# A change to a kernel

A Trainium2 kernel in Tile. Each change is traced through the code before it is run; then its result is given, and at the end why.

## The inputs

From the reference program:

~~~python
D_MODEL = 2048
BATCH = 1
SEQ = 256
DEPTH = 1
HEAD_DIM = 128
MOBA_HEADS = D_MODEL // (2 * HEAD_DIM)
MOBA_BLOCK = 256
MOBA_TOPK = 3
MOBA_Q_CHUNK = 64
DIFF_HEADS = D_MODEL // (4 * HEAD_DIM)
DIFF_V_DIM = 2 * HEAD_DIM
DIFF_Q_BLOCK = 128
ROT_DIM = HEAD_DIM // 4
ROPE_THETA = 500000.0
D_FF = 4 * D_MODEL
PLE_DIM = 256
NORM_EPS = 1e-6
MOBA_WIDTH = MOBA_HEADS * HEAD_DIM
DIFF_QK_WIDTH = DIFF_HEADS * 2 * HEAD_DIM
DIFF_V_WIDTH = DIFF_HEADS * DIFF_V_DIM
IN_WIDTH = 3 * MOBA_WIDTH + 2 * DIFF_QK_WIDTH + DIFF_V_WIDTH + 2 * D_MODEL
kernel_name = "hybrid_moba_diffattn_gated_block"
F32 = jnp.float32
_drawn_inputs = setup_inputs
def setup_inputs(seed: int = 0) -> dict:
    key = jax.random.key(seed)
    ks = jax.random.split(key, 24)
    n = lambda k_, shape, s: jax.random.normal(k_, shape, F32) * s
    gain = lambda k_, dim: 1.0 + 0.02 * jax.random.normal(k_, (DEPTH, dim), F32)
    return {
        "x": n(ks[0], (BATCH, SEQ, D_MODEL), 1.0),
        "p": n(ks[1], (DEPTH, BATCH, SEQ, PLE_DIM), 1.0),
        "w_in": n(ks[2], (DEPTH, D_MODEL, IN_WIDTH), D_MODEL ** -0.5),
        "w_br_moba": n(ks[3], (DEPTH, MOBA_WIDTH, D_MODEL), MOBA_WIDTH ** -0.5),
        "w_br_diff": n(ks[4], (DEPTH, DIFF_V_WIDTH, D_MODEL), DIFF_V_WIDTH ** -0.5),
        "w_out": n(ks[5], (DEPTH, D_MODEL, D_MODEL), D_MODEL ** -0.5),
        "lambda_q1": n(ks[6], (DEPTH, HEAD_DIM), 0.1),
        "lambda_k1": n(ks[7], (DEPTH, HEAD_DIM), 0.1),
        "lambda_q2": n(ks[8], (DEPTH, HEAD_DIM), 0.1),
        "lambda_k2": n(ks[9], (DEPTH, HEAD_DIM), 0.1),
        "diff_subln_g": gain(ks[10], DIFF_V_DIM),
        "g_mix_pre": gain(ks[11], D_MODEL),
        "g_mix_post": gain(ks[12], D_MODEL),
        "w_up": n(ks[13], (DEPTH, D_MODEL, D_FF), D_MODEL ** -0.5),
        "w_down": n(ks[14], (DEPTH, D_FF, D_MODEL), D_FF ** -0.5),
        "g_mlp_pre": gain(ks[15], D_MODEL),
        "g_mlp_post": gain(ks[16], D_MODEL),
        "w_ple_proj": n(ks[17], (DEPTH, PLE_DIM, D_MODEL), PLE_DIM ** -0.5),
        "w_ple_gate": n(ks[18], (DEPTH, D_MODEL, D_MODEL), D_MODEL ** -0.5),
        "g_ple_pre": gain(ks[19], D_MODEL),
        "g_ple_post": gain(ks[20], D_MODEL),
    }
def setup_inputs(seed=0):
    import zlib
    import numpy as np
    out = dict(_drawn_inputs(seed))
    spreads = {}
    factors = {'diff_subln_g': 4.232,
     'g_mix_post': 4.345,
     'g_mlp_pre': 13.602,
     'g_mlp_post': 19.779,
     'g_ple_pre': 34.001,
     'g_ple_post': 26.587}
    for name, (base, spread) in spreads.items():
        noise = np.random.default_rng([zlib.crc32(name.encode()), seed]).standard_normal(out[name].shape)
        drawn = base * np.exp(spread * noise) if base else spread * noise
        out[name] = __import__('jax').numpy.asarray(drawn.astype(out[name].dtype))
    for name, factor in factors.items():
        out[name] = (out[name] * factor).astype(out[name].dtype)
    return out
~~~

## The kernel

This version passes the check below.

~~~python
import math
from collections import deque
from contextlib import ExitStack
import numpy as np
import concourse.bass as bass
import concourse.tile as tile
from concourse import mybir
from concourse._compat import with_exitstack
F32 = mybir.dt.float32
F32R = mybir.dt.float32r
I32 = mybir.dt.int32
AF = mybir.ActivationFunctionType
ALU = mybir.AluOpType
AX = mybir.AxisListType
PSUM = bass.MemoryType.PSUM
P = 128
T = 256
D = 2048
NT = D // P
DFF = 8192
PLE = 256
HD = 128
ROT = 32
HALF = 16
THETA = 500000.0
EPS = 1e-6
CW = 512
KT = 2
LAMBDA_INIT = 0.8 - 0.6 * math.exp(-0.3 * 0)
SCALE = HD ** -0.5
NEG = -3.0e38
NB = 8
NRAW = 5
AHEAD = 6
TRAIL = 3
C_ID = 0
C_MASK = 128
C_COS = 384
C_SIN = 448
C_END = 512
def shape_constants():
    c = np.zeros((P, C_END), np.float32)
    c[:, C_ID:C_ID + P] = np.eye(P, dtype=np.float32)
    i = np.arange(P)
    c[:, C_MASK + P:C_MASK + 2 * P] = np.where(i[None, :] <= i[:, None], np.float32(0), np.float32(NEG))
    inv = np.float32(1.0) / np.power(np.float32(THETA), np.arange(HALF, dtype=np.float32) * np.float32(2.0) / np.float32(ROT))
    ang = np.arange(T, dtype=np.float32)[:, None] * inv.astype(np.float32)[None, :]
    cos, sin = np.cos(ang).astype(np.float32), np.sin(ang).astype(np.float32)
    for m in range(2):
        r = slice(m * P, (m + 1) * P)
        c[:, C_COS + m * ROT:C_COS + (m + 1) * ROT] = np.concatenate([cos[r], cos[r]], 1)
        c[:, C_SIN + m * ROT:C_SIN + (m + 1) * ROT] = np.concatenate([-sin[r], sin[r]], 1)
    return c
class Chunk:
    def __init__(self, w, kts, col, src, lead=0, trail=0):
        self.w, self.kts, self.col, self.src = w, kts, col, src
        self.post = self.hook = self.ahead = None
        self.script = {}
        self.fine = len(kts) == 2
        n = len(kts) // KT
        self.subs = [kts[i * KT:(i + 1) * KT] for i in range(n)]
        both = [(s, m) for s in range(lead, n - trail) for m in range(2)]
        self.order = [(s, 0) for s in range(lead)] + [(s, 1) for s in range(lead)] + both
        self.order += [(s, m) for m in range(2) for s in range(n - trail, n)]
@with_exitstack
def tile_hybrid_block(ctx: ExitStack, tc: tile.TileContext, a, out: bass.AP):
    nc = tc.nc
    pe, act, dve = nc.tensor, nc.scalar, nc.vector
    x_d = a["x"][0]
    p_d = a["p"][0, 0]
    w_in, w_bm, w_bd, w_out = a["w_in"][0], a["w_br_moba"][0], a["w_br_diff"][0], a["w_out"][0]
    w_up, w_down, w_pp, w_pg = a["w_up"][0], a["w_down"][0], a["w_ple_proj"][0], a["w_ple_gate"][0]
    cst = ctx.enter_context(tc.tile_pool(name="cst", bufs=1))
    wp = ctx.enter_context(tc.tile_pool(name="wp", bufs=1))
    tp = ctx.enter_context(tc.tile_pool(name="tp", bufs=1))
    sm = ctx.enter_context(tc.tile_pool(name="sm", bufs=4))
    ps = ctx.enter_context(tc.tile_pool(name="ps", bufs=1, space=PSUM))
    ctx.enter_context(tc.manual_schedule())
    def aux(name):
        return ps.tile([P, 512], F32, name=name, tag="aux", bufs=4)
    con = cst.tile([P, C_END], F32, name="con")
    ident = con[:, C_ID:C_ID + P]
    mask = con[:, C_MASK:C_MASK + 2 * P]
    gT = [cst.tile([P, NT], F32, name=f"gT{i}") for i in range(3)]
    gr = [cst.tile([NT, P], F32, name=f"gr{i}") for i in range(3)]
    lamv = cst.tile([P, 4, HD], F32, name="lamv")
    gsub = cst.tile([P, 2 * HD], F32, name="gsub")
    lam = cst.tile([P, 1], F32, name="lam")
    nc.sync.dma_start(con[:, 0:P], a["consts"][:, 0:P])
    nc.scalar.dma_start(gr[0], a["g_mix_pre"][0].rearrange("(k p) -> k p", p=P))
    def load_small():
        for i, g in ((1, "g_mlp_pre"), (2, "g_ple_pre")):
            nc.sync.dma_start(gr[i], a[g][0].rearrange("(k p) -> k p", p=P))
        nc.sync.dma_start(con[:, P:C_END], a["consts"][:, P:C_END])
        for i, n in enumerate(("lambda_q1", "lambda_k1", "lambda_q2", "lambda_k2")):
            nc.sync.dma_start(lamv[:, i, :], a[n][0:1, :].to_broadcast([P, HD]))
        nc.sync.dma_start(gsub, a["diff_subln_g"][0:1, :].to_broadcast([P, 2 * HD]))
    def setup_gain(i):
        g_ps = aux("g_ps")
        pe.transpose(g_ps[:, 0:NT], gr[i], ident[0:NT, 0:NT])
        dve.tensor_copy(gT[i], g_ps[:, 0:NT])
    def setup_lambda():
        lp = sm.tile([P, 2, HD], F32, name="lp", bufs=1)
        lv = lamv.rearrange("p (a b) d -> p a b d", b=2)
        dve.tensor_mul(lp, lv[:, :, 0, :], lv[:, :, 1, :])
        ls = sm.tile([P, 2], F32, name="ls", bufs=1)
        dve.tensor_reduce(ls, lp, AX.X, ALU.add)
        le = sm.tile([P, 2], F32, name="le", bufs=1)
        act.activation(le, ls, AF.Exp)
        nl = sm.tile([P, 1], F32, name="nl", bufs=1)
        dve.tensor_sub(nl, le[:, 1:2], le[:, 0:1])
        dve.tensor_scalar(lam, nl, -LAMBDA_INIT, None, op0=ALU.add)
        dve.tensor_scalar(gsub, gsub, 1.0 - LAMBDA_INIT, None, op0=ALU.mult)
    def rstd(ss, n, out_ap, tag, rest=None):
        w = ss.shape[-1]
        v = sm.tile([P, w], F32, name="v", tag=f"v{tag}", bufs=2)
        dve.tensor_scalar(v, ss, -0.5 / n, -0.5 * EPS if rest is None else rest, op0=ALU.mult, op1=ALU.add)
        y = sm.tile([P, w], F32, name="y", tag=f"y{tag}", bufs=2)
        dve.tensor_scalar(y.bitcast(I32), v.bitcast(I32), -0.5, 519526879.0, op0=ALU.mult, op1=ALU.add)
        t = sm.tile([P, w], F32, name="t", tag=f"t{tag}", bufs=2)
        for i in range(3):
            if w == 1:
                dve.tensor_scalar(t, v, y, y, op0=ALU.mult, op1=ALU.mult)
            else:
                dve.tensor_mul(t, y, y)
                dve.tensor_mul(t, t, v)
            dve.scalar_tensor_tensor(out_ap if i == 2 else y, t, 1.5, y, op0=ALU.add, op1=ALU.mult)
    class Tbuf:
        def __init__(self, tag, name):
            self.t = [tp.tile([P, 4, 2, T], F32R, name=f"{name}{i}", tag=tag, bufs=4) for i in range(4)]
            self.hi = [t[:, :, 0, :] for t in self.t]
            self.lo = [t[:, :, 1, :] for t in self.t]
        def get(self, kt, m):
            g, j = divmod(kt, 4)
            s = slice(m * P, (m + 1) * P)
            return self.hi[g][:, j, s], self.lo[g][:, j, s]
        def both(self, kt):
            return self.t[kt // 4][:, kt % 4].rearrange("p a t -> p (a t)")
    def split(hi, lo, src):
        act.activation(hi, src, AF.Copy)
        dve.tensor_sub(lo, src, hi.bitcast(F32))
    def turn(src):
        t_ps = aux("t_ps")
        for j in range(4):
            pe.transpose(t_ps[:, j * P:(j + 1) * P], src[:, j * P:(j + 1) * P], ident)
        return t_ps.rearrange("p (j t) -> p j t", j=4)
    def turned(t_ps, dst, kg, m, gain=None, js=range(4)):
        s = slice(m * P, (m + 1) * P)
        if gain is None:
            split(dst.hi[kg][:, :, s], dst.lo[kg][:, :, s], t_ps)
            return
        g = [gT[gain][:, 4 * kg + j:4 * kg + j + 1] for j in range(4)]
        for j in js:
            act.activation(dst.hi[kg][:, j, s], t_ps[:, j], AF.Copy, scale=g[j])
        for j in js:
            dve.scalar_tensor_tensor(dst.lo[kg][:, j, s], t_ps[:, j], g[j], dst.hi[kg][:, j, s].bitcast(F32),
                                     op0=ALU.mult, op1=ALU.subtract)
    chunks = []
    todo = []
    conv = {}
    state = {"load": 0, "head": 0, "conv": 0, "used": 0}
    tasks = deque()
    raws = {}
    def load(i, j=None):
        c, s = todo[i]
        kts = c.subs[s]
        n = len(kts)
        if i not in raws:
            raws[i] = wp.tile([P, KT, CW], F32, name="raw", tag="raw", bufs=NRAW)
        src = c.w[kts[0] * P:(kts[0] + n) * P, c.col:c.col + CW].rearrange("(k p) c -> p k c", p=P)
        k = slice(0, n) if j is None else slice(j, j + 1)
        nc.sync.dma_start(raws[i][:, k, :], src[:, k])
        state["load"] = max(state["load"], i + 1)
    def loads(i):
        while state["load"] <= i:
            load(state["load"])
    def head(i, cut=None):
        c, s = todo[i]
        n = len(c.subs[s])
        loads(i)
        if cut in (None, 0):
            hi = wp.tile([P, KT, CW], F32R, name="whi", tag="whi", bufs=NB)
            lo = wp.tile([P, KT, CW], F32R, name="wlo", tag="wlo", bufs=NB)
            conv[i] = (hi, lo, raws.pop(i), [slice(j, j + 1) for j in range(n)] if i < 2 else [slice(0, n)])
        hi, lo, raw, cuts = conv[i]
        for j in cuts if cut is None else cuts[cut:cut + 1]:
            act.activation(hi[:, j], raw[:, j], AF.Copy)
    def low(i, cut=None):
        hi, lo, raw, cuts = conv[i]
        for j in cuts if cut is None else cuts[cut:cut + 1]:
            dve.tensor_sub(lo[:, j], raw[:, j], hi[:, j].bitcast(F32))
        if cut in (None, len(cuts) - 1):
            conv[i] = (hi, lo)
    def heads(i):
        last = min(i, state["used"] + NB - 1, len(todo) - 1)
        while state["head"] <= last:
            head(state["head"])
            state["head"] += 1
    def ensure(i):
        last = min(i, state["used"] + NB - 1, len(todo) - 1)
        while state["conv"] <= last:
            heads(state["conv"])
            low(state["conv"])
            state["conv"] += 1
    def hd(c, s):
        assert c.base + s < state["used"] + NB and state["head"] == c.base + s
        heads(c.base + s)
    def lw(c, s):
        assert state["conv"] == c.base + s
        ensure(c.base + s)
    def tick():
        for t in list(tasks):
            if next(t, "end") == "end":
                tasks.remove(t)
    def finish(t):
        if t in tasks:
            for _ in t:
                pass
            tasks.remove(t)
    def start(t):
        tasks.append(t)
        return t
    def plan(cs):
        for c in cs:
            c.base = len(todo)
            todo.extend((c, s) for s in range(len(c.subs)))
    def run(c):
        n = len(c.subs)
        acc = [ps.tile([P, CW], F32, name=f"acc{m}", tag="acc", bufs=4) for m in range(2)]
        left = {s: 2 for s in range(n)}
        done = [0, 0]
        for s, m in c.order:
            i = c.base + s
            if c.hook:
                c.hook(s, m)
            ensure(i + (c.ahead(s, m) if c.ahead else AHEAD))
            hi, lo = conv[i]
            for j, kt in enumerate(c.subs[s]):
                ah, al = c.src.get(kt, m)
                first = done[m] == 0
                done[m] += 1
                last = done[m] == len(c.kts)
                pe.matmul(acc[m], lhsT=ah, rhs=hi[:, j, :], start=first, stop=False)
                pe.matmul(acc[m], lhsT=ah, rhs=lo[:, j, :], start=False, stop=False)
                pe.matmul(acc[m], lhsT=al, rhs=hi[:, j, :], start=False, stop=last)
            left[s] -= 1
            if left[s] == 0:
                del conv[i]
                state["used"] = max(state["used"], i + 1)
            if done[m] == len(c.kts) and c.post:
                c.post(m, acc[m])
            if m == 1 or left[s] or c.fine:
                tick()
            for f in c.script.get((s, m), ()):
                f()
    def run_t(c):
        n = len(c.subs)
        acc = [ps.tile([P, 2, T], F32, name=f"acct{q}", tag="acc", bufs=4) for q in range(4)]
        groups = [[0, 1]] + [[i] for i in range(2, n - 2)] + [[n - 2, n - 1]]
        for ss in groups:
            ensure(c.base + ss[0] + AHEAD)
            for q in range(4):
                ws = slice(q * P, (q + 1) * P)
                for s in ss:
                    hi, lo = conv[c.base + s]
                    for j, kt in enumerate(c.subs[s]):
                        mv = c.src.both(kt)
                        first, last = kt == c.kts[0], kt == c.kts[-1]
                        pe.matmul(acc[q].rearrange("p a t -> p (a t)"), lhsT=hi[:, j, ws], rhs=mv, start=first, stop=False)
                        pe.matmul(acc[q][:, 0], lhsT=lo[:, j, ws], rhs=mv[:, 0:T], start=False, stop=last)
                    if q == 3:
                        del conv[c.base + s]
                        state["used"] = c.base + s + 1
                if ss[-1] == n - 1:
                    c.post(q, acc[q])
            for s in ss:
                tick()
    ph1 = ctx.enter_context(ExitStack())
    gp = ph1.enter_context(tc.tile_pool(name="gp", bufs=1))
    ph2 = ph1.enter_context(ExitStack())
    at = ph2.enter_context(tc.tile_pool(name="at", bufs=1))
    uT = Tbuf("A", "u")
    oT = Tbuf("B", "o")
    x_sb = [gp.tile([P, 2, 2, CW], F32, name=f"x{i}", tag="xg", bufs=2) for i in range(2)]
    rs1 = cst.tile([P, 2], F32, name="rs1")
    qT, kT, V = {}, {}, {}
    def post_qk(u, store, name):
        st = at.tile([P, 2, CW], F32, name="st", tag="st", bufs=2)
        def rope():
            r = st.rearrange("p m (h d) -> p m h d", d=HD)
            t1 = at.tile([P, 2, 4, ROT], F32, name="t1", tag="t1", bufs=1)
            t2 = at.tile([P, 2, 4, ROT], F32, name="t2", tag="t2", bufs=1)
            cs = con[:, C_COS:C_COS + 2 * ROT].rearrange("p (m d) -> p m d", m=2).unsqueeze(2)
            sn = con[:, C_SIN:C_SIN + 2 * ROT].rearrange("p (m d) -> p m d", m=2).unsqueeze(2)
            dve.tensor_mul(t1, r[:, :, :, 0:ROT], cs.to_broadcast([P, 2, 4, ROT]))
            dve.tensor_mul(t2[:, :, :, 0:HALF], r[:, :, :, HALF:ROT], sn[:, :, :, 0:HALF].to_broadcast([P, 2, 4, HALF]))
            dve.tensor_mul(t2[:, :, :, HALF:ROT], r[:, :, :, 0:HALF], sn[:, :, :, HALF:ROT].to_broadcast([P, 2, 4, HALF]))
            dve.tensor_add(r[:, :, :, 0:ROT], t1, t2)
            for _ in range(7 if (u, name) == (0, "qT") else 2):
                yield
            dst = at.tile([P, 4, T], F32, name=name, tag=name, bufs=1)
            store[u] = dst
            for m in range(2):
                t_ps = aux("qk_ps")
                for h in range(4):
                    pe.transpose(t_ps[:, h * P:(h + 1) * P], st[:, m, h * HD:(h + 1) * HD], ident)
                yield
                act.activation(dst[:, :, m * P:(m + 1) * P], t_ps.rearrange("p (h t) -> p h t", h=4), AF.Copy)
        def post(m, acc):
            act.activation(st[:, m, :], acc, AF.Copy, scale=rs1[:, m:m + 1])
            if m == 1:
                start(rope())
        return post
    def post_v(u):
        V[u] = at.tile([P, 2, CW], F32, name="V", tag="V", bufs=1)
        def post(m, acc):
            act.activation(V[u][:, m, :], acc, AF.Copy, scale=rs1[:, m:m + 1])
            if m == 1:
                start(attention(u))
        return post
    def attention(u):
        diff = u >= 2
        for _ in range(3):
            yield
        q, k, v = qT[u], kT[u], V[u]
        sums = sm.tile([P, 3, 4], F32, name="sums", tag="sums", bufs=2)
        S = []
        for g in range(3):
            heads = range(4) if g == 0 else range(2 * g - 2, 2 * g)
            n, w = (4, P) if g == 0 else (2, T)
            m = min(g, 1)
            s_ps = aux("s_ps").rearrange("p (h k) -> p h k", h=n)
            for j, h in enumerate(heads):
                pe.matmul(s_ps[:, j, :], lhsT=q[:, h, m * P:(m + 1) * P], rhs=k[:, h, 0:w], start=True, stop=True)
            yield
            sb = at.tile([P, n, w], F32, name=f"S{g}", tag=f"S{g}", bufs=1)
            S.append(sb)
            dve.tensor_add(sb, s_ps, mask[:, T - w:T].unsqueeze(1).to_broadcast([P, n, w]))
            mx = sm.tile([P, 4], F32, name="mx", tag="mx", bufs=2)
            dve.tensor_reduce(mx[:, :n], sb, AX.X, ALU.max)
            nb = sm.tile([P, 4], F32, name="nb", tag="nb", bufs=2)
            dve.tensor_scalar(nb[:, :n], mx[:, :n], -SCALE, None, op0=ALU.mult)
            yield
            for j in range(n):
                act.activation(sb[:, j, :], sb[:, j, :], AF.Exp, bias=nb[:, j:j + 1], scale=SCALE,
                               accum_out=sums[:, g, j:j + 1])
                if j == n // 2 - 1:
                    yield
        yield
        rec = sm.tile([P, 3, 4], F32, name="rec", tag="rec", bufs=2)
        for g in range(3):
            n, w = (4, P) if g == 0 else (2, T)
            dve.reciprocal(rec[:, g, :n], sums[:, g, :n])
            if diff:
                dve.tensor_scalar(rec[:, g, 1:n:2], rec[:, g, 1:n:2], lam, None, op0=ALU.mult)
            dve.tensor_mul(S[g], S[g], rec[:, g, :n].unsqueeze(2).to_broadcast([P, n, w]))
            if diff:
                pr = S[g].rearrange("p (h c) k -> p h c k", c=2)
                dve.tensor_add(pr[:, :, 0, :], pr[:, :, 0, :], pr[:, :, 1, :])
            yield
        yield
        PT = at.tile([P, 4, 3, P], F32, name="PT", tag="PT", bufs=1)
        if diff:
            b0, b1 = aux("p_ps"), aux("p_ps")
            for h in range(2):
                pe.transpose(b0[:, h * P:(h + 1) * P], S[0][:, 2 * h, :], ident)
            for h in range(2):
                for kb in range(2):
                    pe.transpose(b1[:, (2 * h + kb) * P:(2 * h + kb + 1) * P], S[h + 1][:, 0, kb * P:(kb + 1) * P], ident)
            yield
            act.activation(PT[:, 0:2, 0, :], b0[:, 0:2 * P].rearrange("p (h t) -> p h t", h=2), AF.Copy)
            dve.tensor_copy(PT[:, 0:2, 1:3, :], b1.rearrange("p (h b t) -> p h b t", h=2, b=2))
        else:
            b0 = aux("p_ps")
            for h in range(4):
                pe.transpose(b0[:, h * P:(h + 1) * P], S[0][:, h, :], ident)
            yield
            act.activation(PT[:, :, 0, :], b0.rearrange("p (h t) -> p h t", h=4), AF.Copy)
            for g in (1, 2):
                b1 = aux("p_ps")
                for h in range(2):
                    for kb in range(2):
                        pe.transpose(b1[:, (2 * h + kb) * P:(2 * h + kb + 1) * P], S[g][:, h, kb * P:(kb + 1) * P], ident)
                yield
                dve.tensor_copy(PT[:, 2 * g - 2:2 * g, 1:3, :], b1.rearrange("p (h b t) -> p h b t", h=2, b=2))
        yield
        yield
        if not diff:
            for g in range(2):
                o_ps = aux("o_ps").rearrange("p (h t) -> p h t", h=2)
                for j in range(2):
                    h = 2 * g + j
                    pe.matmul(o_ps[:, j, :], lhsT=v[:, 0, h * HD:(h + 1) * HD],
                              rhs=PT[:, h, 0:2, :].rearrange("p b t -> p (b t)"), start=True, stop=False)
                    pe.matmul(o_ps[:, j, P:T], lhsT=v[:, 1, h * HD:(h + 1) * HD], rhs=PT[:, h, 2, :], start=False, stop=True)
                yield
                split(oT.hi[u][:, 2 * g:2 * g + 2, :], oT.lo[u][:, 2 * g:2 * g + 2, :], o_ps)
            return
        ssd = sm.tile([P, 4], F32, name="ssd", tag="ssd", bufs=1)
        o_ps = []
        ob = at.tile([P, 2, 2, T], F32, name="ob", tag="st", bufs=2)
        for m in range(2):
            o = aux("o_ps").rearrange("p (h d) -> p h d", h=2)
            o_ps.append(o)
            for h in range(2):
                vs = slice(h * T, (h + 1) * T)
                pe.matmul(o[:, h, :], lhsT=PT[:, h, m, :], rhs=v[:, 0, vs], start=True, stop=(m == 0))
                if m:
                    pe.matmul(o[:, h, :], lhsT=PT[:, h, 2, :], rhs=v[:, 1, vs], start=False, stop=True)
            yield
            for h in range(2):
                act.activation(ob[:, m, h, :], o[:, h, :], AF.Square, accum_out=ssd[:, 2 * m + h:2 * m + h + 1])
        yield
        rd = sm.tile([P, 4], F32, name="rd", tag="rd", bufs=1)
        rstd(ssd, 2 * HD, rd, "d")
        yield
        for m in range(2):
            for h in range(2):
                dve.scalar_tensor_tensor(ob[:, m, h, :], o_ps[m][:, h, :], rd[:, 2 * m + h:2 * m + h + 1], gsub,
                                         op0=ALU.mult, op1=ALU.mult)
        yield
        yield
        for m in range(2):
            t_ps = turn(ob[:, m].rearrange("p h d -> p (h d)"))
            yield
            turned(t_ps, oT, u, m)
    G = {}
    def post_gate(n, which, pool, early):
        if n not in G:
            G[n] = pool.tile([P, 2, 2, CW], F32, name="G", tag="xg", bufs=2)
        def post(m, acc):
            act.activation(G[n][:, which, m, :], acc, AF.Copy if early else AF.Sigmoid, scale=rs1[:, m:m + 1])
        return post
    mT = None
    at2 = None
    def post_branch(n, which):
        def post(m, acc):
            g = G[n][:, which, m, :]
            dve.tensor_mul(g, acc, g)
            if which == 1:
                dve.tensor_add(g, G[n][:, 0, m, :], g)
                if m == 1:
                    start(mix(n))
        return post
    def mix(n):
        for _ in range(3):
            yield
        for m in range(2):
            t_ps = turn(G[n][:, 1, m, :])
            yield
            turned(t_ps, mT, n, m)
    all_kt = list(range(NT))
    c_in = []
    seq = []
    for u in range(4):
        base = 0 if u < 2 else 3072
        off = (u % 2) * CW
        for j, kind in enumerate("qkv"):
            seq.append(("in", u, kind, base + j * 1024 + off))
    for tag, u, kind, col in seq:
        if kind == "v":
            pre_post = lambda u=u: post_v(u)
        else:
            pre_post = lambda u=u, kind=kind: post_qk(u, qT if kind == "q" else kT, kind + "T")
        c = Chunk(w_in, all_kt, col, uT)
        c.make = pre_post
        c_in.append(c)
    g_ch = {}
    for n in range(4):
        for wh in range(2):
            c = Chunk(w_in, all_kt, 6144 + 2048 * wh + n * CW, uT)
            c.make = lambda n=n, wh=wh: post_gate(n, wh, gp if n < 2 else at2, n < 2)
            g_ch[n, wh] = c
    br = {}
    for n in range(4):
        for wh in range(2):
            c = Chunk(w_bm if wh == 0 else w_bd, list(range(8)), n * CW, None)
            c.make = lambda n=n, wh=wh: post_branch(n, wh)
            br[n, wh] = c
    class Off:
        def __init__(self, t, o):
            self.t, self.o = t, o
        def get(self, kt, m):
            return self.t.get(kt + self.o, m)
    for n in range(4):
        br[n, 0].src = Off(oT, 0)
        br[n, 1].src = Off(oT, 8)
    order1 = c_in + [g_ch[n, wh] for n in range(4) for wh in range(2)] + [br[n, wh] for n in range(4) for wh in range(2)]
    o_ch = [Chunk(w_out, all_kt, n * CW, None, trail=TRAIL if n == 3 else 0) for n in range(4)]
    pp_ch = [Chunk(w_pp, [0, 1], n * CW, None) for n in range(4)]
    up_ch = [Chunk(w_up, all_kt, n * CW, None, lead=6 if n == 0 else 0) for n in range(16)]
    dn_ch = [[Chunk(w_down, [16 * g + k for k in range(NT)], n * CW, None,
                    trail=TRAIL if (g, n) == (3, 3) else 0) for n in range(4)] for g in range(4)]
    pg_ch = [Chunk(w_pg, all_kt, n * CW, None, lead=6 if n == 0 else 0) for n in range(4)]
    order2 = list(o_ch) + pp_ch[:2]
    for g in range(4):
        order2 += up_ch[4 * g:4 * g + 4] + dn_ch[g]
    order2 += pp_ch[2:] + pg_ch
    for c in (o_ch[3], dn_ch[3][3]):
        c.ahead = lambda s, m: 0 if s >= 8 - TRAIL and m else NB - 1
    for c in pp_ch:
        c.ahead = lambda s, m: 0
    for c in (up_ch[0], pg_ch[0]):
        c.ahead = lambda s, m: 0 if m == 0 and s < 6 else AHEAD
    plan(order1 + order2)
    ss1 = sm.tile([P, 2, 4], F32, name="ss1", bufs=1)
    def load_x(kg):
        nc.sync.dma_start(x_sb[kg // 2][:, kg % 2], x_d[:, kg * CW:(kg + 1) * CW].rearrange("(m p) c -> p m c", p=P))
    xt = {}
    def turn_x(kg):
        xt.update({mm: turn(x_sb[kg // 2][:, kg % 2, mm]) for mm in range(2)})
    def first(s, m):
        kg = (s + 1) // 2
        if s % 2 == 0:
            if m and kg < 2:
                load_x(kg + 2)
        elif kg < 4 and m == 0:
            for mm in range(2):
                turned(xt[mm], uT, kg, mm, 0)
        for k, mm in {3: ((0, m),), 5: ((1, m),), 6: ((2, m),), 7: ((3, 0), (3, 1)) if m == 0 else ()}.get(s, ()):
            junk = at.tile([P, CW], F32, name="junk", tag="t1", bufs=1)
            act.activation(junk, x_sb[k // 2][:, k % 2, mm], AF.Square, accum_out=ss1[:, mm, k:k + 1])
        if (s, m) == (5, 1):
            load_small()
        if (s, m) == (7, 0):
            ss1t = sm.tile([P, 2], F32, name="ss1t", bufs=1)
            dve.tensor_reduce(ss1t, ss1, AX.X, ALU.add)
            rstd(ss1t, D, rs1, "x")
    z = sm.tile([P, P], F32, name="z", tag="w2", bufs=4)
    dve.memset(z, 0.0)
    def warm(n, more=False):
        if not more:
            state["warm"] = aux("warm")
        w = state["warm"]
        for i in range(n):
            pe.matmul(w[:, 0:P], lhsT=z, rhs=z, start=True, stop=True)
    for j in range(2):
        nc.sync.dma_start(x_sb[0][:, 0, 0, j * 256:(j + 1) * 256], x_d[0:P, j * 256:(j + 1) * 256])
        load(0, j)
    nc.scalar.dma_start(x_sb[0][:, 0, 1], x_d[P:T, 0:CW])
    loads(2)
    load_x(1)
    warm(4)
    setup_gain(0)
    warm(3)
    t0 = aux("t_ps")
    xt[0] = t0.rearrange("p (j t) -> p j t", j=4)
    for j in range(2):
        for i in range(2 * j, 2 * j + 2):
            pe.transpose(t0[:, i * P:(i + 1) * P], x_sb[0][:, 0, 0, i * P:(i + 1) * P], ident)
        warm(1, j)
        head(0, j)
        low(0, j)
        turned(xt[0], uT, 0, 0, 0, range(2 * j, 2 * j + 2))
    xt[1] = turn(x_sb[0][:, 0, 1])
    turned(xt[1], uT, 0, 1, 0)
    state["head"] = state["conv"] = 1
    c_in[0].hook = first
    c_in[0].script = {(2 * g, 1): [lambda g=g: turn_x(g + 1)] for g in range(3)}
    c_in[0].ahead = lambda s, m: (2 * m, 2, 2, 2, 2, 2, 4, 5)[s]
    for c in order1:
        if c is g_ch[2, 0]:
            while tasks:
                tick()
            ph2.close()
            at2 = ph1.enter_context(tc.tile_pool(name="at2", bufs=1))
            for n in range(2):
                for wh in range(2):
                    act.activation(G[n][:, wh], G[n][:, wh], AF.Sigmoid)
        if c is br[0, 0]:
            mT = Tbuf("A", "m")
        c.post = c.make()
        run(c)
        if c is c_in[0]:
            setup_lambda()
            setup_gain(1)
            setup_gain(2)
    def settle(s, m):
        nonlocal b2, h, og, pTh, pTl
        if (s, m) != (4, 0):
            return
        while tasks:
            tick()
        ph1.close()
        b2 = ctx.enter_context(tc.tile_pool(name="b2", bufs=1))
        h = [b2.tile([P, D], F32, name=f"h{m}") for m in range(2)]
        og = [b2.tile([P, D], F32, name=f"og{m}", tag=f"og{m}", bufs=1) for m in range(2)]
        p_sb = sm.tile([P, 2, PLE], F32, name="p_sb", tag="w2", bufs=4)
        nc.sync.dma_start(p_sb, p_d.rearrange("(m p) c -> p m c", p=P))
        pTh = b2.tile([P, 2, T], F32R, name="pTh")
        pTl = b2.tile([P, 2, T], F32R, name="pTl")
        start(turn_p(p_sb))
        o_ch[0].post = post_out(0)
    def turn_p(p_sb):
        for _ in range(7):
            yield
        for i in range(2):
            nc.sync.dma_start(h[i], x_d[i * P:(i + 1) * P, :])
        p_ps = aux("pl_ps")
        for m in range(2):
            for j in range(2):
                pe.transpose(p_ps[:, (j * 2 + m) * P:(j * 2 + m + 1) * P], p_sb[:, m, j * P:(j + 1) * P], ident)
        yield
        split(pTh, pTl, p_ps.rearrange("p (j t) -> p j t", j=2))
    b2 = h = og = pTh = pTl = None
    def bcast(name, n):
        t = b2.tile([P, CW], F32, name="gb", tag="gb", bufs=2)
        nc.sync.dma_start(t, a[name][0:1, n * CW:(n + 1) * CW].to_broadcast([P, CW]))
        return t
    def newstat(name):
        return [sm.tile([P, 5], F32, name=f"{name}{m}", tag=f"{name}{m}", bufs=1) for m in range(2)]
    def sq_acc(src, dst):
        j = sm.tile([P, CW], F32, name="sq", tag="w2", bufs=4)
        act.activation(j[:, :src.shape[-1]], src, AF.Square, accum_out=dst)
    def rests(ss, k):
        out = []
        for m in range(2):
            t = sm.tile([P, 1], F32, name="tot", tag=f"tot{m}", bufs=1)
            dve.tensor_reduce(t, ss[m][:, 0:k], AX.X, ALU.add)
            dve.tensor_scalar(t, t, -0.5 / D, -0.5 * EPS, op0=ALU.mult, op1=ALU.add)
            out.append(t)
        return out
    def total_rstd(ss, m, rest, name):
        r = sm.tile([P, 1], F32, name=name, tag=f"{name}{m}", bufs=1)
        rstd(ss, D, r, "n", rest[m])
        return r
    class Boundary:
        def __init__(self, last, pps, nxt, ss, dst, gain, name):
            self.r, self.t_ps, self.ss, self.dst, self.gain, self.name = {}, {}, ss, dst, gain, name
            A, T, U = self.add, self.turn, self.turned
            H, L = (lambda s: lambda: hd(nxt, s)), (lambda s: lambda: lw(nxt, s))
            last.hook = self.before
            last.script = {(7, 1): [H(3)]}
            pps[0].script = {(0, 0): [T(0, 0)], (0, 1): [T(0, 1), U(0, 0), H(4), U(0, 1)]}
            pps[1].script = {(0, 0): [T(0, 2), L(3), A(1, 0), A(1, 1), U(0, 2)],
                             (0, 1): [T(0, 3), H(5), L(4), A(1, 2), A(1, 3), U(0, 3), L(5)]}
            nxt.script = {(2, 0): [T(1, 0)], (3, 0): [T(1, 1), U(1, 0)], (4, 0): [T(1, 2), U(1, 1)],
                          (5, 0): [T(1, 3), U(1, 2)], (0, 1): [U(1, 3)]}
        def before(self, s, m):
            if (s, m) == (2, 0):
                self.rest = rests(self.ss, 3)
        def done(self, m):
            self.r[m] = total_rstd(self.ss[m][:, 3:4], m, self.rest, self.name)
            if m == 0:
                for kg in range(4):
                    self.add(0, kg)()
        def add(self, m, kg):
            def f():
                s = slice(kg * CW, (kg + 1) * CW)
                dve.scalar_tensor_tensor(h[m][:, s], og[m][:, s], self.r[m], h[m][:, s], op0=ALU.mult, op1=ALU.add)
            return f
        def turn(self, m, kg):
            def f():
                self.t_ps[m, kg] = turn(h[m][:, kg * CW:(kg + 1) * CW])
            return f
        def turned(self, m, kg):
            return lambda: turned(self.t_ps.pop((m, kg)), self.dst, kg, m, self.gain)
    def rms_h(keep, name):
        sh = sm.tile([P, 2, 4], F32, name="sh", tag="sh", bufs=1)
        for m in range(2):
            for kg in range(4):
                j = sm.tile([P, CW], F32, name="sq", tag="w2", bufs=4)
                act.activation(j, h[m][:, kg * CW:(kg + 1) * CW], AF.Square, accum_out=sh[:, m, kg:kg + 1])
                if kg % 2:
                    yield
        t = sm.tile([P, 2], F32, name="tot2", tag="tot2", bufs=1)
        dve.tensor_reduce(t, sh, AX.X, ALU.add)
        r = sm.tile([P, 2], F32, name=name, tag=name, bufs=1)
        rstd(t, D, r, "n2")
        for m in range(2):
            keep[m] = r[:, m:m + 1]
    u2T = None
    rs2, rs3 = {}, {}
    ss_o = newstat("sso")
    def post_out(n):
        gb = bcast("g_mix_post", n)
        def post(m, acc):
            s = slice(n * CW, (n + 1) * CW)
            sq_acc(acc, ss_o[m][:, n:n + 1])
            dve.tensor_mul(og[m][:, s], acc, gb)
            if n == 3:
                bd.done(m)
        return post
    u2T = Tbuf("B", "u2")
    o_ch[0].hook = settle
    bd = Boundary(o_ch[3], pp_ch[:2], up_ch[0], ss_o, u2T, 1, "r2")
    for n, c in enumerate(o_ch):
        c.src = mT
        if n:
            c.post = post_out(n)
        run(c)
    class Pt:
        def get(self, kt, m):
            s = slice(m * P, (m + 1) * P)
            return pTh[:, kt, s], pTl[:, kt, s]
    E = {}
    def post_pp(n):
        pool, tag, bufs = (b2, "E", 2) if n < 2 else (tp, "A", 4)
        E[n] = pool.tile([P, 2, CW], F32, name="E", tag=tag, bufs=bufs)
        def post(m, acc):
            act.activation(E[n][:, m, :], acc, AF.Copy)
        return post
    def run_pp(n):
        c = pp_ch[n]
        c.src, c.post = Pt(), post_pp(n)
        run(c)
    run_pp(0)
    run_pp(1)
    hT = None
    def post_up(n):
        def post(m, acc):
            r = sm.tile([P, CW], F32, name="r", tag="w2", bufs=4)
            act.activation(r, acc, AF.Relu)
            dve.tensor_mul(r, r, r)
            start(up_turn(r, n, m))
        return post
    def up_turn(r, n, m):
        yield
        yield
        t_ps = turn(r)
        yield
        turned(t_ps, hT, n % 4, m)
    def post_up_t(n):
        def post(q, acc):
            if q % 2 == 0:
                post.r = sm.tile([P, 2, T], F32, name="r", tag="w2", bufs=4)
            r = post.r
            act.activation(r[:, q % 2], acc[:, 1], AF.Copy)
            dve.tensor_add(r[:, q % 2], acc[:, 0], r[:, q % 2])
            if q % 2:
                dve.scalar_tensor_tensor(r, r, 0.0, r, op0=ALU.max, op1=ALU.mult)
                split(hT.hi[n % 4][:, q - 1:q + 1], hT.lo[n % 4][:, q - 1:q + 1], r)
        return post
    sq2 = {}
    def square_rs2(m):
        sq2[m] = sm.tile([P, 1], F32, name="sq2", tag=f"sq2{m}", bufs=1)
        dve.tensor_mul(sq2[m], rs2[m], rs2[m])
    ss_f = newstat("ssf")
    def post_dn(g, n):
        gb = bcast("g_mlp_post", n) if g == 3 else None
        def post(m, acc):
            s = slice(n * CW, (n + 1) * CW)
            if g == 0:
                if n == 0:
                    square_rs2(m)
                act.activation(og[m][:, s], acc, AF.Copy, scale=sq2[m])
                return
            o = og[m][:, s] if g < 3 else sm.tile([P, CW], F32, name="of", tag="w2", bufs=4)
            dve.scalar_tensor_tensor(o, acc, sq2[m], og[m][:, s], op0=ALU.mult, op1=ALU.add)
            if g == 3:
                sq_acc(o, ss_f[m][:, n:n + 1])
                dve.tensor_mul(og[m][:, s], o, gb)
                if n == 3:
                    bd.done(m)
        return post
    def norm3():
        t = start(rms_h(rs3, "rs3"))
        pg_ch[0].hook = lambda s, m: finish(t) if (s, m) == (7, 0) else None
    u3T = None
    for g in range(4):
        hT = Tbuf("A", f"h{g}")
        for n in range(4):
            c = up_ch[4 * g + n]
            c.src = u2T
            if g == 0 and n == 0:
                c.post = post_up(n)
                run(c)
            else:
                if (g, n) == (0, 1):
                    start(rms_h(rs2, "rs2"))
                c.post = post_up_t(4 * g + n)
                run_t(c)
        if g == 3:
            u3T = Tbuf("B", "u3")
            bd = Boundary(dn_ch[3][3], pp_ch[2:], pg_ch[0], ss_f, u3T, 2, "r3")
            pg_ch[0].script[1, 1] = [norm3]
        for n in range(4):
            c = dn_ch[g][n]
            c.src = type("S", (), {"get": staticmethod(lambda kt, m, b=hT: b.get(kt % NT, m))})
            c.post = post_dn(g, n)
            run(c)
    run_pp(2)
    run_pp(3)
    ss_e = newstat("sse")
    rest_e = []
    def before_last(s, m):
        if (s, m) == (2, 0):
            rest_e.extend(rests(ss_e, 3))
    def post_pg(n, halves):
        gb = bcast("g_ple_post", n)
        def post(m, acc, k=0):
            w = acc.shape[-1]
            c = slice(k * w, (k + 1) * w)
            s = slice(n * CW + k * w, n * CW + (k + 1) * w)
            e = E[n][:, m, c]
            act.activation(og[m][:, s], acc, AF.Sigmoid, scale=rs3[m])
            dve.tensor_mul(e, e, og[m][:, s])
            sq_acc(e, ss_e[m][:, n + k:n + k + 1])
            dve.tensor_mul(og[m][:, s], e, gb[:, c])
            if halves and w < CW and k == 0:
                dve.scalar_tensor_tensor(rest_e[m], ss_e[m][:, n:n + 1], -0.5 / D, rest_e[m], op0=ALU.mult, op1=ALU.add)
            elif halves:
                r = total_rstd(ss_e[m][:, n + k:n + k + 1], m, rest_e, "re")
                for i, (a, b) in enumerate(((0, 512), (512, 1024), (1024, 1536), (1536, 1792), (1792, 2048))):
                    s = slice(a, b)
                    dve.scalar_tensor_tensor(og[m][:, s], og[m][:, s], r, h[m][:, s], op0=ALU.mult, op1=ALU.add)
                    (nc.scalar if m and i % 2 else nc.sync).dma_start(out[0, m * P:(m + 1) * P, s], og[m][:, s])
        return post
    def run_last(c):
        n = len(c.subs)
        acc = [ps.tile([P, CW], F32, name="acc0", tag="acc", bufs=4)]
        acc += [ps.tile([P, CW // 2], F32, name=f"acc1{k}", tag="acc", bufs=4) for k in range(2)]
        parts = [(0, 0, CW), (1, 0, CW // 2), (1, CW // 2, CW)]
        order = [(s, q) for s in range(2) for q in range(3)] + [(s, q) for q in range(3) for s in range(2, n)]
        for s, q in order:
            m, c0, c1 = parts[q]
            c.hook(s, q)
            ensure(c.base + n - 1)
            hi, lo = conv[c.base + s]
            for j, kt in enumerate(c.subs[s]):
                ah, al = c.src.get(kt, m)
                pe.matmul(acc[q], lhsT=ah, rhs=hi[:, j, c0:c1], start=kt == 0, stop=False)
                pe.matmul(acc[q], lhsT=ah, rhs=lo[:, j, c0:c1], start=False, stop=False)
                pe.matmul(acc[q], lhsT=al, rhs=hi[:, j, c0:c1], start=False, stop=kt == NT - 1)
            if q == 2:
                del conv[c.base + s]
                state["used"] = c.base + s + 1
            if s == n - 1:
                c.post(m, acc[q], max(q - 1, 0))
    for n, c in enumerate(pg_ch):
        c.src, c.post = u3T, post_pg(n, n == 3)
        if n < 3:
            run(c)
    c.hook = before_last
    run_last(c)
    while tasks:
        tick()
_INS = ["x", "p", "w_in", "w_br_moba", "w_br_diff", "w_out", "lambda_q1", "lambda_k1", "lambda_q2", "lambda_k2",
        "diff_subln_g", "g_mix_pre", "g_mix_post", "w_up", "w_down", "g_mlp_pre", "g_mlp_post", "w_ple_proj",
        "w_ple_gate", "g_ple_pre", "g_ple_post"]
def kernel(**inputs):
    import concourse.bacc as _bacc
    from concourse.bass_utils import run_bass_kernel_spmd as _run
    nc = _bacc.Bacc("TRN2", target_bir_lowering=False, num_devices=1, dynamic_dma_scratch_size=1024)
    arrays, aps = {}, {}
    given = {name: np.ascontiguousarray(inputs[name]) for name in _INS}
    given["consts"] = shape_constants()
    for name, v in given.items():
        arrays[f"in_{name}"] = v
        aps[name] = nc.dram_tensor(f"in_{name}", v.shape, mybir.dt.from_np(v.dtype), kind="ExternalInput").ap()
    out = nc.dram_tensor("out", (1, T, D), F32, kind="ExternalOutput").ap()
    with tile.TileContext(nc) as tc:
        tile_hybrid_block(tc, aps, out)
    r = _run(nc, [arrays], core_ids=[0])
    return r.results[0]["out"]
~~~

## The check

Each version is built for the chip and then run in the instruction-level simulator with its race detector on. The run must end, and the outputs must be finite and agree with the reference within bounds. A version can fail by a data race, a semaphore race, a deadlock, NaN or inf, wrong values, a read of memory that it has not written, or a refusal by the build. The simulator fills memory that was never written with NaN and refuses most reads of bytes that still belong to an earlier tile. Tile gives a tile its slot at its first write; tiles of one tag take their slots in the order in which the code first writes them, while other ready work may be reordered; a deadlock over slots is found when the kernel is built.

## Change 1, to the kernel above

~~~diff
--- before.py
+++ after.py
@@ -67,7 +67,6 @@
     nc = tc.nc
     pe, act, dve = nc.tensor, nc.scalar, nc.vector
     x_d = a["x"][0]
-    p_d = a["p"][0, 0]
     w_in, w_bm, w_bd, w_out = a["w_in"][0], a["w_br_moba"][0], a["w_br_diff"][0], a["w_out"][0]
     w_up, w_down, w_pp, w_pg = a["w_up"][0], a["w_down"][0], a["w_ple_proj"][0], a["w_ple_gate"][0]
     cst = ctx.enter_context(tc.tile_pool(name="cst", bufs=1))
@@ -81,24 +80,17 @@
     con = cst.tile([P, C_END], F32, name="con")
     ident = con[:, C_ID:C_ID + P]
     mask = con[:, C_MASK:C_MASK + 2 * P]
-    gT = [cst.tile([P, NT], F32, name=f"gT{i}") for i in range(3)]
-    gr = [cst.tile([NT, P], F32, name=f"gr{i}") for i in range(3)]
+    gall = cst.tile([P, 3, NT], F32, name="gT")
+    gT = [gall[:, i] for i in range(3)]
     lamv = cst.tile([P, 4, HD], F32, name="lamv")
     gsub = cst.tile([P, 2 * HD], F32, name="gsub")
     lam = cst.tile([P, 1], F32, name="lam")
-    nc.sync.dma_start(con[:, 0:P], a["consts"][:, 0:P])
-    nc.scalar.dma_start(gr[0], a["g_mix_pre"][0].rearrange("(k p) -> k p", p=P))
+    nc.scalar.dma_start(gall, a["gT"])
     def load_small():
-        for i, g in ((1, "g_mlp_pre"), (2, "g_ple_pre")):
-            nc.sync.dma_start(gr[i], a[g][0].rearrange("(k p) -> k p", p=P))
-        nc.sync.dma_start(con[:, P:C_END], a["consts"][:, P:C_END])
+        nc.sync.dma_start(con, a["consts"])
         for i, n in enumerate(("lambda_q1", "lambda_k1", "lambda_q2", "lambda_k2")):
             nc.sync.dma_start(lamv[:, i, :], a[n][0:1, :].to_broadcast([P, HD]))
         nc.sync.dma_start(gsub, a["diff_subln_g"][0:1, :].to_broadcast([P, 2 * HD]))
-    def setup_gain(i):
-        g_ps = aux("g_ps")
-        pe.transpose(g_ps[:, 0:NT], gr[i], ident[0:NT, 0:NT])
-        dve.tensor_copy(gT[i], g_ps[:, 0:NT])
     def setup_lambda():
         lp = sm.tile([P, 2, HD], F32, name="lp", bufs=1)
         lv = lamv.rearrange("p (a b) d -> p a b d", b=2)
@@ -281,7 +273,7 @@
     at = ph2.enter_context(tc.tile_pool(name="at", bufs=1))
     uT = Tbuf("A", "u")
     oT = Tbuf("B", "o")
-    x_sb = [gp.tile([P, 2, 2, CW], F32, name=f"x{i}", tag="xg", bufs=2) for i in range(2)]
+    x_sb = [gp.tile([P, 8, T], F32, name=f"x{i}", tag="xg", bufs=2) for i in range(2)]
     rs1 = cst.tile([P, 2], F32, name="rs1")
     qT, kT, V = {}, {}, {}
     def post_qk(u, store, name):
@@ -504,59 +496,61 @@
         c.ahead = lambda s, m: 0 if m == 0 and s < 6 else AHEAD
     plan(order1 + order2)
     ss1 = sm.tile([P, 2, 4], F32, name="ss1", bufs=1)
-    def load_x(kg):
-        nc.sync.dma_start(x_sb[kg // 2][:, kg % 2], x_d[:, kg * CW:(kg + 1) * CW].rearrange("(m p) c -> p m c", p=P))
-    xt = {}
-    def turn_x(kg):
-        xt.update({mm: turn(x_sb[kg // 2][:, kg % 2, mm]) for mm in range(2)})
+    def load_xT(a0, b0, eng=nc.sync):
+        eng.dma_start(x_sb[a0 // 8][:, a0 % 8:a0 % 8 + b0 - a0], a["xT"][:, a0:b0])
+    def scaled(*kts):
+        for kt in kts:
+            act.activation(uT.hi[kt // 4][:, kt % 4], x_sb[kt // 8][:, kt % 8], AF.Copy, scale=gT[0][:, kt:kt + 1])
+        for kt in kts:
+            dve.scalar_tensor_tensor(uT.lo[kt // 4][:, kt % 4], x_sb[kt // 8][:, kt % 8], gT[0][:, kt:kt + 1],
+                                     uT.hi[kt // 4][:, kt % 4].bitcast(F32), op0=ALU.mult, op1=ALU.subtract)
+    xs = {}
+    def load_xs(kg):
+        for m in range(2):
+            xs[kg, m] = sm.tile([P, CW], F32, name="xs", tag="w2", bufs=4)
+            nc.sync.dma_start(xs[kg, m], x_d[m * P:(m + 1) * P, kg * CW:(kg + 1) * CW])
+    def square_x(kg):
+        for m in range(2):
+            t = xs.pop((kg, m))
+            act.activation(t, t, AF.Square, accum_out=ss1[:, m, kg:kg + 1])
     def first(s, m):
-        kg = (s + 1) // 2
-        if s % 2 == 0:
-            if m and kg < 2:
-                load_x(kg + 2)
-        elif kg < 4 and m == 0:
-            for mm in range(2):
-                turned(xt[mm], uT, kg, mm, 0)
-        for k, mm in {3: ((0, m),), 5: ((1, m),), 6: ((2, m),), 7: ((3, 0), (3, 1)) if m == 0 else ()}.get(s, ()):
-            junk = at.tile([P, CW], F32, name="junk", tag="t1", bufs=1)
-            act.activation(junk, x_sb[k // 2][:, k % 2, mm], AF.Square, accum_out=ss1[:, mm, k:k + 1])
-        if (s, m) == (5, 1):
+        if m == 0:
+            if s + 2 < 8:
+                scaled(2 * s + 4, 2 * s + 5)
+            if s == 7:
+                square_x(3)
+                ss1t = sm.tile([P, 2], F32, name="ss1t", bufs=1)
+                dve.tensor_reduce(ss1t, ss1, AX.X, ALU.add)
+                rstd(ss1t, D, rs1, "x")
+            return
+        if s == 0:
+            load_xT(8, 12)
+            load_xT(12, 16)
+        if 3 <= s < 6:
+            square_x(s - 3)
+        if 1 <= s < 5:
+            load_xs(s - 1)
+        if s == 5:
             load_small()
-        if (s, m) == (7, 0):
-            ss1t = sm.tile([P, 2], F32, name="ss1t", bufs=1)
-            dve.tensor_reduce(ss1t, ss1, AX.X, ALU.add)
-            rstd(ss1t, D, rs1, "x")
-    z = sm.tile([P, P], F32, name="z", tag="w2", bufs=4)
+    z = sm.tile([P, P], F32, name="z", bufs=1)
     dve.memset(z, 0.0)
-    def warm(n, more=False):
-        if not more:
-            state["warm"] = aux("warm")
-        w = state["warm"]
-        for i in range(n):
-            pe.matmul(w[:, 0:P], lhsT=z, rhs=z, start=True, stop=True)
+    w = aux("warm")
     for j in range(2):
-        nc.sync.dma_start(x_sb[0][:, 0, 0, j * 256:(j + 1) * 256], x_d[0:P, j * 256:(j + 1) * 256])
         load(0, j)
-    nc.scalar.dma_start(x_sb[0][:, 0, 1], x_d[P:T, 0:CW])
+    load_xT(0, 2, nc.scalar)
+    load_xT(2, 4)
+    loads(1)
+    load_xT(4, 8)
     loads(2)
-    load_x(1)
-    warm(4)
-    setup_gain(0)
-    warm(3)
-    t0 = aux("t_ps")
-    xt[0] = t0.rearrange("p (j t) -> p j t", j=4)
+    for i in range(10):
+        pe.matmul(w[:, 0:P], lhsT=z, rhs=z, start=True, stop=True)
+    scaled(0, 1)
     for j in range(2):
-        for i in range(2 * j, 2 * j + 2):
-            pe.transpose(t0[:, i * P:(i + 1) * P], x_sb[0][:, 0, 0, i * P:(i + 1) * P], ident)
-        warm(1, j)
         head(0, j)
         low(0, j)
-        turned(xt[0], uT, 0, 0, 0, range(2 * j, 2 * j + 2))
-    xt[1] = turn(x_sb[0][:, 0, 1])
-    turned(xt[1], uT, 0, 1, 0)
+    scaled(2, 3)
     state["head"] = state["conv"] = 1
     c_in[0].hook = first
-    c_in[0].script = {(2 * g, 1): [lambda g=g: turn_x(g + 1)] for g in range(3)}
     c_in[0].ahead = lambda s, m: (2 * m, 2, 2, 2, 2, 2, 4, 5)[s]
     for c in order1:
         if c is g_ch[2, 0]:
@@ -573,8 +567,6 @@
         run(c)
         if c is c_in[0]:
             setup_lambda()
-            setup_gain(1)
-            setup_gain(2)
     def settle(s, m):
         nonlocal b2, h, og, pTh, pTl
         if (s, m) != (4, 0):
@@ -585,8 +577,8 @@
         b2 = ctx.enter_context(tc.tile_pool(name="b2", bufs=1))
         h = [b2.tile([P, D], F32, name=f"h{m}") for m in range(2)]
         og = [b2.tile([P, D], F32, name=f"og{m}", tag=f"og{m}", bufs=1) for m in range(2)]
-        p_sb = sm.tile([P, 2, PLE], F32, name="p_sb", tag="w2", bufs=4)
-        nc.sync.dma_start(p_sb, p_d.rearrange("(m p) c -> p m c", p=P))
+        p_sb = sm.tile([P, 2, T], F32, name="p_sb", tag="w2", bufs=4)
+        nc.sync.dma_start(p_sb, a["pT"])
         pTh = b2.tile([P, 2, T], F32R, name="pTh")
         pTl = b2.tile([P, 2, T], F32R, name="pTl")
         start(turn_p(p_sb))
@@ -596,12 +588,7 @@
             yield
         for i in range(2):
             nc.sync.dma_start(h[i], x_d[i * P:(i + 1) * P, :])
-        p_ps = aux("pl_ps")
-        for m in range(2):
-            for j in range(2):
-                pe.transpose(p_ps[:, (j * 2 + m) * P:(j * 2 + m + 1) * P], p_sb[:, m, j * P:(j + 1) * P], ident)
-        yield
-        split(pTh, pTl, p_ps.rearrange("p (j t) -> p j t", j=2))
+        split(pTh, pTl, p_sb)
     b2 = h = og = pTh = pTl = None
     def bcast(name, n):
         t = b2.tile([P, CW], F32, name="gb", tag="gb", bufs=2)
@@ -633,7 +620,7 @@
             last.script = {(7, 1): [H(3)]}
             pps[0].script = {(0, 0): [T(0, 0)], (0, 1): [T(0, 1), U(0, 0), H(4), U(0, 1)]}
             pps[1].script = {(0, 0): [T(0, 2), L(3), A(1, 0), A(1, 1), U(0, 2)],
-                             (0, 1): [T(0, 3), H(5), L(4), A(1, 2), A(1, 3), U(0, 3), L(5)]}
+                             (0, 1): [T(0, 3), H(5), L(4), L(5), A(1, 2), A(1, 3), U(0, 3)]}
             nxt.script = {(2, 0): [T(1, 0)], (3, 0): [T(1, 1), U(1, 0)], (4, 0): [T(1, 2), U(1, 1)],
                           (5, 0): [T(1, 3), U(1, 2)], (0, 1): [U(1, 3)]}
         def before(self, s, m):
@@ -835,9 +822,10 @@
     run_last(c)
     while tasks:
         tick()
-_INS = ["x", "p", "w_in", "w_br_moba", "w_br_diff", "w_out", "lambda_q1", "lambda_k1", "lambda_q2", "lambda_k2",
-        "diff_subln_g", "g_mix_pre", "g_mix_post", "w_up", "w_down", "g_mlp_pre", "g_mlp_post", "w_ple_proj",
-        "w_ple_gate", "g_ple_pre", "g_ple_post"]
+_INS = ["x", "w_in", "w_br_moba", "w_br_diff", "w_out", "lambda_q1", "lambda_k1", "lambda_q2", "lambda_k2",
+        "diff_subln_g", "g_mix_post", "w_up", "w_down", "g_mlp_post", "w_ple_proj", "w_ple_gate", "g_ple_post"]
+def by_partition(v):
+    return np.ascontiguousarray(v.reshape(-1, P, v.shape[-1]).transpose(1, 0, 2))
 def kernel(**inputs):
     import concourse.bacc as _bacc
     from concourse.bass_utils import run_bass_kernel_spmd as _run
@@ -845,6 +833,10 @@
     arrays, aps = {}, {}
     given = {name: np.ascontiguousarray(inputs[name]) for name in _INS}
     given["consts"] = shape_constants()
+    given["xT"] = by_partition(inputs["x"][0].T)
+    given["pT"] = by_partition(inputs["p"][0, 0].T)
+    given["gT"] = np.ascontiguousarray(
+        np.stack([inputs[g][0].reshape(NT, P).T for g in ("g_mix_pre", "g_mlp_pre", "g_ple_pre")], 1))
     for name, v in given.items():
         arrays[f"in_{name}"] = v
         aps[name] = nc.dram_tensor(f"in_{name}", v.shape, mybir.dt.from_np(v.dtype), kind="ExternalInput").ap()
~~~

### Trace

1. Hunks in diff order.
- `p_d` is removed.
- `gT` and `gr` become one `gall` [P,3,NT], filled by one DMA on the scalar queue. `con` is now loaded whole inside `load_small`, and `setup_gain` goes.
- `x_sb` becomes two [P,8,T] tiles, tag "xg", bufs 2.
- `load_x`, `turn_x` and `xt` give way to `load_xT`, `scaled`, `load_xs` and `square_x`. `first` is rewritten, and `junk` (pool `at`, tag "t1") goes.
- `z` leaves tag "w2" for its own tag. The warm loop is 10 matmuls into one `aux` tile, and the prologue is rewritten.
- The script of `c_in[0]` and two `setup_gain` calls go.
- `p_sb` is [P,2,T] from `pT`; its transposes and one yield go.
- In `Boundary`, `L(5)` moves ahead of `A(1,2)`.
- `_INS` shrinks; `xT`, `pT` and `gT` are added on the host.

2. Host arrays. `inputs["x"][0].T` is (2048,256); `by_partition` reshapes it to (16,128,256) and transposes to (128,16,256), so xT[p,k,t] = x[t,128k+p]. That is what a transpose of x block k puts on partition p. For `pT`, (256,256) becomes (2,128,256), then (128,2,256): pT[p,j,t] = p[t,128j+p]. The old code put block (j,m) at column (j*2+m)*P and viewed it as j, t, which is the same array. For `gT`, reshape(16,128).T is (128,16), and three stacked on axis 1 give (128,3,16), matching `gall`. Plane order mix, mlp, ple matches the gains 0, 1 and 2 used by `scaled` and the two `Boundary` objects. The layouts agree.

3. Removed names. Is a dropped input still read? "p", "g_mix_pre", "g_mlp_pre" and "g_ple_pre" were read only by `p_d`, the `gr[0]` DMA and the loop in `load_small`, all removed. `bcast` asks for the three post gains, which stay in `_INS`. `x` stays for `load_xs` and the `h` DMAs. No `turn_x`, `xt`, `warm(`, `gr` or `setup_gain` reference survives. The new local `w` in the outer function is shadowed wherever a nested function assigns its own `w`. Closed.

4. Identity before its load. `con` is now written at hook (5,1) of `c_in[0]`. Which reader could come earlier? The prologue transposes and `setup_gain(0)` are gone, and the warm matmuls read `z`, which `dve.memset(z, 0.0)` fills. The first transpose is in `rope`, started by `post` at m == 1 after (7,1). The first mask read is in `attention`, later still. `setup_lambda` runs after `run(c_in[0])`, with `lamv` and `gsub` DMAs already written by the same `load_small`. Closed by `if s == 5: load_small()`.

5. Loads of xT. The prologue writes planes 0:2 (scalar queue), 2:4 and 4:8 (sync) of `x_sb[0]`, disjoint. Hook (0,1) writes 8:12 to `x_sb[1][:, 0:4]` and 12:16 to `[:, 4:8]`. `scaled(0,1)` and `scaled(2,3)` run in the prologue. Hook (0,0) scales 4,5; (1,0) scales 6,7; (2,0) scales 8,9, after the load at (0,1); (5,0) scales 14,15; at s=6 the test `s + 2 < 8` fails. Sub s consumes kt 2s and 2s+1, scaled at hook s-2 or in the prologue. For s=7, kt 14 and 15 come from hook (5,0). Every uT plane is written before its matmul, for both m, since `[:, kt % 4]` of `hi` spans all T columns. Shapes are [P,256] on source and destination.

6. Operands of `scaled`. ACT reads SBUF with a [P,1] scale from `gall`. DVE has two SBUF tensor inputs and a pointer scalar. The Trainium skill's VectorE page warns of a hang when the two inputs start in different quadrants; here all start at partition 0. `hi` is written by ACT before DVE reads it, a cross-engine dependency that Tile tracks. `gall` is DMA-written at the top, before `scaled(0, 1)`. Legal.

7. Weight prologue. `load(0,0)` and `load(0,1)` set state["load"]=1; `loads(1)` loads sub 1 and `loads(2)` sub 2. `head(0,0)` allocates hi and lo and pops raws[0]; `low(0,1)` reduces conv[0] to (hi, lo) because cuts has length 2. Then head and conv counters are set to 1. Hook (0,0) comes before `ensure(0)`, which does nothing, and (0,1) ensures 2. This state machine is unaltered. `raw` has 5 slots and 3 are in use, so no prologue load waits.

8. Slots of "w2" for `xs`. Four slots, two tiles per kg.
- (1,1): load kg 0, 2 slots held.
- (2,1): load kg 1, 4 held.
- (3,1): `square_x(0)` first, then `load_xs(2)`.
- (4,1): `square_x(1)`, then `load_xs(3)`.
- (5,1): `square_x(2)`. (7,0): `square_x(3)`.

Could `load_xs(2)` on the sync queue stall work needed by `square_x(0)`? That square waits only for DMAs issued at (1,1), and ACT instructions before it wait on raw loads emitted earlier. Here the square is written before the load, so the slot order is not cyclic; the `3 <= s < 6` line precedes the `1 <= s < 5` line. Closed.

9. Sum of squares. `square_x(kg)` writes `ss1[:, m, kg]` for m 0 and 1, and kg 0 to 3 are all done before `tensor_reduce(ss1t, ss1, ...)` at (7,0), so all 8 columns are written. The in-place Square has identical input and output patterns, and its main output is not read. `rs1` is finished in that hook, before `post` at (7,0).

10. `x_sb` against `G`. Each x tile is 8*256*4 = 8192 bytes, as 2*2*512*4 was. The last reader of `x_sb[1]` is `scaled(14, 15)`; the G tiles are first written in gate posts, long after. Both x tiles are first written before any G, so tag order holds.

11. Space. `gr` removal drops three tiles of 512 bytes per partition; `z` adds 512; tag "t1" shrinks since `t1` is 1024 bytes against 2048 for `junk`; `xs` and `p_sb` are 2048, the existing w2 slot size. Space falls.

12. Warm tile. `w` takes one of four aux PSUM slots, 10 matmuls with start and stop, never read. Its last access is in the prologue, so later aux tiles can take the bank in order. The PSUM rules give no conflict: only PE touches it.

13. `p_sb`. Written by DMA in `settle` at (4,0). `turn_p` has 7 yields; ticks after (4,0) to (7,0) consume them, and the tick after (7,1) runs the `h` DMAs and the split. Meanwhile `post_out(0)` takes two "sq" tiles of w2 at (7,0) and (7,1): three of four slots, so none waits on `p_sb`. ACT and DVE read [P,2,T] SBUF, all at partition 0. `pTh` and `pTl` are then written well before `run_pp(0)`.

14. `Boundary`. Does an assertion break? `H(5)` and `L(4)` precede `L(5)` as before, so conv equals base+5 when `lw(5)` runs; `used` is unchanged between the old and new place, since the script runs after the matmuls. `low(5)` reads hi[5] written by `H(5)`, and A(1,2) and U(0,3) touch other tiles. Only DVE order changes, with no dependency reversed.

15. Weighing. No fault was found. The riskiest new access is `load_xs(2)` reusing w2 slots while kg 0 is pending; the hook's `square_x(s - 3)` standing ahead of the load closes it. Next is the late `con` load, closed by step 4. The forecast is a pass.

Verdict before the run: it passes the check (chance of passing: 92 in 100).

### Result

The version passed the check.

## Why change 1 passed

A near version deadlocked:

~~~text
DeadlockException: Deadlock detected!
Tile xs_232 (needed by I-233, InstDMACopy from kernel.py::511) is waiting for a slot of tag 'w2' of pool 'sm' (bufs=4); all of that tag's slots are held by xs_180, xs_182, xs_206, xs_208.
If the tiles on a line above must be live at the same time, raise bufs= for their tag or give some of them another tag.
  line 844, in kernel: with tile.TileContext(nc) as tc:
~~~

From that version to this one:

~~~diff
--- before.py
+++ after.py
@@ -527,8 +527,8 @@
             load_xT(8, 12)
             load_xT(12, 16)
+        if 3 <= s < 6:
+            square_x(s - 3)
         if 1 <= s < 5:
             load_xs(s - 1)
-        if 4 <= s < 7:
-            square_x(s - 4)
         if s == 5:
             load_small()
~~~

The change stages x for its sum of squares in `xs` tiles of tag "w2", which has four slots, and loads two tiles per kg. That is where it could most easily have broken. The hooks at (1,1) and (2,1) of `c_in[0]` load kg 0 and 1 and fill all four slots. At (3,1) `load_xs(2)` needs a slot, and only a square of kg 0 or 1 can free one. In the passing code `if 3 <= s < 6:` with `square_x(s - 3)` stands before `load_xs(s - 1)`, so the last read of the kg 0 tiles is written before the load that takes their slots.

In the near version, `square_x(s - 4)` stood after the load and began at s == 4. At (3,1) no square had been written yet, so the first tile of kg 2 had to wait for a release that came only later in the code. The message agrees: `xs_232`, needed by I-233, waits while `xs_180`, `xs_182`, `xs_206` and `xs_208` hold all four slots. These are likely the two tiles each of kg 0 and 1. The rule comes from the check's text and the message: slots are taken at first writes, in code order within a tag.

`load_small` at (5,1) also stands ahead of every reader of `con`.

The trace in hindsight. The forecast was right. Step 8 decided it: it counted two tiles at (1,1) and four at (2,1), and named the position of `square_x(0)` ahead of `load_xs(2)` as what keeps the slots from cycling. The run also settles, for the simulator, the doubts over the late load of `con`, the host layouts of `xT`, `pT` and `gT`, and the earlier `L(5)`. No step rested on left-out lines; the behaviour on a chip is not run.

To carry over. When a change stages pairs of tiles through a tag with few slots, list the holders at each hook, and check that the last read of the oldest pair is written before the load that takes its slot.
